# A change to a kernel

A Trainium2 kernel in raw Bass for eight cores. Each change is traced through the code before it is run; then its result is given, and at the end why.

## The inputs

From the reference program:

~~~python
D_MODEL = 1024
BATCH = 8
SEQ = 8192
DEPTH = 1
MIX_WIDTH = D_MODEL
POOL_WIDTH = MIX_WIDTH // 2
POOL_WINDOWS = (2, 4, 8, 16)
N_POOL_GROUPS = len(POOL_WINDOWS)
POOL_GROUP = POOL_WIDTH // N_POOL_GROUPS
HGRN_WIDTH = MIX_WIDTH - POOL_WIDTH
HGRN_HEAD_DIM = 128
HGRN_HEADS = HGRN_WIDTH // HGRN_HEAD_DIM
CHUNK = 64
D_FF = 2816
EPS = 1e-6
IN_COLS = POOL_WIDTH + 5 * HGRN_WIDTH
kernel_name = "hybrid_pool_hgrn2_macaron_encoder"
def setup_inputs(seed: int = 0) -> dict:
    key = jax.random.key(seed)
    ks = jax.random.split(key, 20)
    f32 = jnp.float32
    def nrm(k, shape, fan_in):
        return jax.random.normal(k, shape, f32) * (fan_in ** -0.5)
    def gain(k, shape):
        return 1.0 + 0.02 * jax.random.normal(k, shape, f32)
    return {
        "x": jax.random.normal(ks[0], (BATCH, SEQ, D_MODEL), f32),
        "norm_ffn1": gain(ks[1], (DEPTH, D_MODEL)),
        "w_ffn1_gate": nrm(ks[2], (DEPTH, D_MODEL, D_FF), D_MODEL),
        "w_ffn1_up": nrm(ks[3], (DEPTH, D_MODEL, D_FF), D_MODEL),
        "w_ffn1_down": nrm(ks[4], (DEPTH, D_FF, D_MODEL), D_FF),
        "norm_mix": gain(ks[5], (DEPTH, D_MODEL)),
        "w_in": nrm(ks[6], (DEPTH, D_MODEL, IN_COLS), D_MODEL),
        "pool_w": nrm(ks[7], (DEPTH, N_POOL_GROUPS, POOL_GROUP, POOL_GROUP), POOL_GROUP),
        "pool_scale": gain(ks[8], (DEPTH, POOL_WIDTH)),
        "hgrn_lb": 0.1 * jax.random.normal(ks[9], (2, DEPTH + 1, HGRN_WIDTH), f32),
        "hgrn_gnorm": gain(ks[10], (DEPTH, HGRN_HEAD_DIM)),
        "w_out": nrm(ks[11], (DEPTH, MIX_WIDTH, D_MODEL), MIX_WIDTH),
        "norm_ffn2": gain(ks[12], (DEPTH, D_MODEL)),
        "w_ffn2_gate": nrm(ks[13], (DEPTH, D_MODEL, D_FF), D_MODEL),
        "w_ffn2_up": nrm(ks[14], (DEPTH, D_MODEL, D_FF), D_MODEL),
        "w_ffn2_down": nrm(ks[15], (DEPTH, D_FF, D_MODEL), D_FF),
        "norm_final": gain(ks[16], (D_MODEL,)),
    }
~~~

## The kernel

This version passes the check below. Parts that the changes do not touch are left out, as marked.

~~~python
import numpy as np
from contextlib import ExitStack
import concourse.bass as bass
import concourse.mybir as mybir
from concourse.bass_utils import run_bass_kernel_spmd
F32 = mybir.dt.float32
BF16 = mybir.dt.bfloat16
AF = mybir.ActivationFunctionType
ALU = mybir.AluOpType
D = 1024
DFF = 2816
NF = DFF // 128
NK = D // 128
SEQ = 8192
NCORES = 8
# ... lines 16 to 31 stand in the diff
        deps = []
        for k in r:
            x = self.lw.get(k)
            if x is not None:
                deps.append(x)
        for k in w:
            x = self.lw.get(k)
            if x is not None:
# ... lines 40 to 73 stand in the diff
            key = ("dma", op.dma) if op.dma is not None else ("eng", op.eng)
            need = {}
            for d_ in op.deps:
                if d_.val > need.get(d_.semkey, 0):
                    need[d_.semkey] = d_.val
            ws = []
            wd = waited.setdefault(op.eng, {})
            for sk, v in need.items():
                if wd.get(sk, 0) >= v:
                    continue
                wd[sk] = v
                ws.append((sk, v))
            op.waits = ws
            if op.needs_inc:
                cnt[key] = cnt.get(key, 0) + (16 if op.dma is not None else 1)
                op.semkey = key
                op.val = cnt[key]
        return list(cnt.keys())
    def emit(self, nc, es):
        keys = self.finalize()
# ... lines 94 to 100 left out
        def run(eng_name):
            def body(e):
                for op in per.get(eng_name, []):
                    for sk, v in op.waits:
                        e.wait_ge(sems[sk], v)
                    if op.fn is None:
                        continue
                    ins = op.fn(e)
                    if op.needs_inc:
                        ins.then_inc(sems[op.semkey], 16 if op.dma is not None else 1)
            return body
        block.sync(run("sp"))
        block.scalar(run("act"))
# ... lines 114 to 119 stand in the diff
    rc = np.zeros((3, 4, 128), np.float32)
    for g, w in enumerate(POOL_WINDOWS):
        full = np.zeros((Sv, Sv), np.float32)
        cnts = np.zeros(Sv, np.float32)
# ... lines 124 to 129 left out
        for var in range(3):
            c = var
            rc[var, g] = 1.0 / cnts[c * 128:(c + 1) * 128]
            for pos in range(3):
                sc = c + pos - 1
                if 0 <= sc < 3:
                    B[var, pos, g] = full[sc * 128:(sc + 1) * 128, c * 128:(c + 1) * 128]
    return B, rc
def _consts():
    ident = np.eye(128, dtype=np.float32)
# ... lines 140 to 144 left out
    scanm[:, 0::128] = 0.0
    B, rc = _pool_tables()
    Bl = np.ascontiguousarray(B.reshape(36, 128, 128).transpose(1, 0, 2)).reshape(128, 36 * 128)
    rcl = np.ascontiguousarray(rc.reshape(1, 12 * 128))
# ... lines 149 to 155 stand in the diff
        self.esz = 4 if dt == F32 else 2
        assert off % 4 == 0
        nb = (nelem * self.esz + 3) // 4 * 4
        assert off + nb <= ARENA_BYTES, ("arena overflow", off, nb)
        a = arena[:, off // 4:(off + nb) // 4]
        if dt != F32:
            a = a.bitcast(BF16)
        self.ap = a[:, 0:nelem]
    def pg(self, e0=0, n=None):
        if n is None:
            n = self.nelem - e0
        b0 = self.off + e0 * self.esz
        b1 = self.off + (e0 + n) * self.esz - 1
        return [("pg", i) for i in range(b0 // PAGE, b1 // PAGE + 1)]
class Carver:
    def __init__(self, arena, start, end=ARENA_BYTES):
        self.arena, self.off, self.end = arena, start, end
    def tile(self, nelem, dt):
        t = T_(self.arena, self.off, nelem, dt)
        nb = nelem * t.esz
# ... lines 176 to 182 stand in the diff
    nc = bass.Bass("TRN2", target_bir_lowering=False)
    def din(name, shape):
        return nc.dram_tensor(name, shape, F32, kind="ExternalInput").ap()
    skind = "ExternalOutput" if debug else "Internal"
    def dscr(name, shape, dt):
        return nc.dram_tensor(name, shape, dt, kind=skind).ap()
    x_d = din("x", [S, D])
    wg_d = [din("wg1", [D, DFF]), din("wg2", [D, DFF])]
    wu_d = [din("wu1", [D, DFF]), din("wu2", [D, DFF])]
    wd_d = [din("wd1", [DFF, D]), din("wd2", [DFF, D])]
    win_d = din("win", [D, 3072])
    wout_d = din("wout", [D, D])
    poolw_d = din("poolw", [4, 128, 128])
    nw_d = din("nw", [4, D])
# ... lines 197 to 199 left out
    ident_d = din("c_ident", [128, 128])
# ... lines 201 to 205 left out
    out_d = nc.dram_tensor("out", [S, D], F32, kind="ExternalOutput").ap()
    H_d = dscr("H", [S, D], F32)
    REC_d = [dscr("REC0", [NCH, 128, 1536], BF16), dscr("REC1", [NCH, 128, 1536], BF16)]
    VV_d = dscr("VV", [NCH, 128, 512], BF16)
# ... lines 210 to 221 stand in the diff
    EPS_AP = EPS_T[:]
    stt = sb("stt", [128, 64], F32)
    lbt = sb("lbt", [128, 16], F32)
# ... lines 225 to 383 stand in the diff
        WINv = WIN.ap.rearrange("p (k c) -> p k c", k=NK)
        srcv = win_d.rearrange("(k p) c -> p k c", p=128)
        for pc in range(6):
            wl = []
            for k in range(NK):
                wl += WIN.pg(k * 3072 + pc * 512, 512)
            P.add("pool", lambda e, pc=pc: e.dma_start(out=WINv[:, :, pc * 512:(pc + 1) * 512], in_=srcv[:, :, pc * 512:(pc + 1) * 512]),
                  w=wl, dma=("WIN", pc))
        nwt = cv.tile(D, F32)
        P.add("sp", lambda e: e.dma_start(out=nwt.ap, in_=nw_d[1:2, :].rearrange("a d -> (a d)").partition_broadcast(128)),
              w=nwt.pg() + [("nwt",)], dma=("nwt", "p2", 0))
# ... lines 395 to 411 left out
        ht = [cv.tile(D, F32) for _ in range(4)]
        xn = [cv.tile(D, BF16) for _ in range(2)]
# ... lines 414 to 416 left out
        qs = [[cv.tile(512, F32) for _ in range(4)] for _ in range(2)]
        RST = [cv.tile(4 * 1536, BF16) for _ in range(2)]
# ... lines 419 to 422 left out
        gtmp = [cv.tile(512, F32) for _ in range(2)]
        junk2 = cv.tile(D, BF16)
        NHT = 4
        def rst_pg(d, c, kk_, n):
            return RST[d].pg(((c * 3 + kk_) * 4 + n) * 128, 128)
        def load_h(b):
            for i in range(4):
# ... lines 430 to 436 stand in the diff
            return cnt[0]
        u = uT[0]
        uv = u.ap.rearrange("p (k t) -> p k t", k=NK)
        def norm_stage(b):
            tiles = [b * 4 + i for i in range(4)]
            for ti in tiles:
                xa, xs, col = ht[ti % NHT], xn[ti % 2], 8 + ti % 4
                sq = stt[:, col:col + 1]
                P.add("act", lambda e, xa=xa, sq=sq: e.activation(out=junk2.ap, in_=xa.ap, func=AF.Square, accum_out=sq),
                      r=xa.pg(), w=junk2.pg() + [("st", col)])
            for ti in tiles:
                col = 8 + ti % 4
                sq, rs = stt[:, col:col + 1], stt[:, 32 + col:33 + col]
# ... lines 450 to 453 left out
        def xn_op(ti):
            xa, xs, col = ht[ti % NHT], xn[ti % 2], 8 + ti % 4
            rs = stt[:, 32 + col:33 + col]
            P.add("dve", lambda e, xa=xa, xs=xs, rs=rs: e.scalar_tensor_tensor(out=xs.ap, in0=xa.ap, scalar=rs, in1=nwt.ap, op0=ALU.mult, op1=ALU.mult),
                  r=xa.pg() + [("st", 32 + col), ("nwt",)], w=xs.pg())
        def unit_T(b, i):
            ti = b * 4 + i
            xs = xn[ti % 2]
            bk = 6 + (ti % 2)
            pv = banks[bk][:].bitcast(BF16).rearrange("p (k t) -> p k t", k=NK)
# ... lines 464 to 466 left out
            wl = []
# ... lines 468 to 473 left out
        def unit_tok(b, c0, kind, i):
            bk = nb_() % 2
# ... lines 476 to 650 left out
    def phase3():
        cv = Carver(arena, OFF_WC)
# ... lines 653 to 674 left out
        NR = 4
# ... lines 676 to 682 left out
        hl = [cv.tile(D, F32) for _ in range(4)]
# ... lines 684 to 688 left out
        def run_dir(d):
            order = list(range(NCH)) if d == 0 else list(range(NCH - 1, -1, -1))
            fwd = (d == 0)
            P.add("pool", lambda e: e.memset(St.ap, 0.0), w=St.pg())
            bA = 0
# ... lines 694 to 697 left out
            def ld_rec(i):
                c = order[i]
                sl = i % NR
                P.add("sp", lambda e, c=c, sl=sl: e.dma_start(out=rec[sl].ap, in_=REC_d[d][c]),
                      r=[("dram", "REC%d" % d, c // 4)], w=rec[sl].pg(), dma=("rec", sl))
                P.add("sp", lambda e, c=c, sl=sl: e.dma_start(out=vv[sl].ap, in_=VV_d[c]),
                      r=[("dram", "VV", c // 4)], w=vv[sl].pg(), dma=("vv", sl))
            def ld_b(i):
                c = order[i]
                s3 = i % 3
                s4 = i % 4
                P.add("sp", lambda e, c=c, s3=s3: e.dma_start(out=obl[s3].ap, in_=OB_d[c]), r=[("dram", "OB", c)], w=obl[s3].pg(), dma=("obl", s3))
                P.add("sp", lambda e, c=c, s4=s4: e.dma_start(out=gl[s4].ap, in_=G_d[c]), r=[("dram", "G", c // 4)], w=gl[s4].pg(), dma=("gl", s4))
                lo, hi = max(c - 1, 0), min(c + 1, NCH - 1)
                zv = zl[s3].ap.rearrange("p (j f) -> p j f", j=3)
                P.add("sp", lambda e, lo=lo, hi=hi, c=c, zv=zv: e.dma_start(
                    out=zv[:, lo - c + 1:hi - c + 2, :], in_=Z_d[lo:hi + 1].rearrange("c p f -> p c f")),
                    r=[("dram", "Z", lo // 4), ("dram", "Z", hi // 4)], w=zl[s3].pg(), dma=("zl", s3))
            def ld_h(i):
# ... lines 717 to 723 stand in the diff
                vvv = vv[sl].ap.rearrange("p (n v) -> p n v", n=4)
                return sl, rv, vvv
            def A1_pe(i):
                sl, rv, vvv = views(i)
                pA = banks[bA][:].rearrange("p (n t) -> p n t", n=4)
                bS = bSs[i % 2]
                pS = banks[bS][:].rearrange("p (n t) -> p n t", n=4)
                for n in range(4):
                    P.add("pe", lambda e, pA=pA, rv=rv, n=n: e.matmul(pA[:, n, :], lhsT=rv[:, 1, n, :], rhs=rv[:, 0, n, :], start=True, stop=True),
                          r=rec[sl].pg(), w=BK(bA))
                for n in range(4):
                    P.add("pe", lambda e, pS=pS, rv=rv, vvv=vvv, n=n: e.matmul(pS[:, n, :], lhsT=rv[:, 2, n, :], rhs=vvv[:, n, :], start=True, stop=True),
                          r=rec[sl].pg() + vv[sl].pg(), w=BK(bS))
# ... lines 737 to 752 left out
            def A2_pso(i):
                c = order[i]
                sl, rv, vvv = views(i)
# ... lines 756 to 794 left out
            def PP1(i):
# ... lines 796 to 807 left out
                pl = pooledT[i % 2]
# ... lines 809 to 811 left out
            def PP2(i):
                pl = pooledT[i % 2]
# ... lines 814 to 832 left out
            def S6(i):
                c = order[i]
                s4 = i % 4
                mt = mixT[i % 3]
                mtv = mt.ap.rearrange("p (k t) -> p k t", k=NK)
                h = hl[s4]
                for half in range(2):
                    bk = 6 + half
                    for k in range(NK):
                        P.add("pe", lambda e, bk=bk, k=k, half=half, mtv=mtv: e.matmul(
                            banks[bk][:, :], lhsT=mtv[:, k, :], rhs=WOv[:, k, half * 512:(half + 1) * 512], start=(k == 0), stop=(k == NK - 1)),
                            r=mt.pg(k * 128, 128) + WO.pg(k * D + half * 512, 512), w=BK(bk))
                    hh = h.ap[:, half * 512:(half + 1) * 512]
# ... lines 846 to 852 stand in the diff
                ld_b(0)
            for k in range(-1, NCH + 4):
                if k >= 0 and ok(k + 3):
# ... lines 856 to 881 left out
                    A2_pso(k)
        if 3 in phases:
            run_dir(1)
# ... lines 885 to 903 stand in the diff
    return nc
def _prep_shared(inp):
    ident, maskf, maskb, scanm, Bl, rcl = _consts()
    f = lambda a: np.ascontiguousarray(np.asarray(a, dtype=np.float32))
    hl = f(inp["hgrn_lb"]).reshape(2, 2, 4, 128).transpose(3, 0, 1, 2).reshape(128, 16)
    psc = f(inp["pool_scale"]).reshape(4, 128).T
    nw = np.stack([f(inp["norm_ffn1"])[0], f(inp["norm_mix"])[0], f(inp["norm_ffn2"])[0], f(inp["norm_final"])], 0)
    return {
# ... lines 912 to 914 left out
        "nw": f(nw), "lbp": f(hl), "psc": f(psc), "gn": f(inp["hgrn_gnorm"]).reshape(1, 128),
        "c_ident": ident, "c_maskf": maskf, "c_maskb": maskb, "c_scanm": scanm, "c_bmat": Bl, "c_rc": rcl,
    }
_NC_CACHE = {}
def kernel(**inputs):
    x = np.asarray(inputs["x"], dtype=np.float32)
    B, S, _ = x.shape
    shared = _prep_shared(inputs)
    if S not in _NC_CACHE:
# ... lines 924 to 930 left out
    res = run_bass_kernel_spmd(nc, in_maps, core_ids=list(range(B)))
    return np.stack([np.asarray(r["out"], dtype=np.float32) for r in res.results], 0)
~~~

## The check

Each version is built for the chip and then run in the instruction-level simulator with its race detector on. The run must end, and the outputs must be finite and agree with the reference within bounds. A version can fail by a data race, a semaphore race, a deadlock, NaN or inf, wrong values, a read of memory that it has not written, or a refusal by the build. The simulator fills memory that was never written with NaN and refuses most reads of bytes that still belong to an earlier tile.

## Change 1, to the kernel above

~~~diff
--- before.py
+++ after.py
@@ -16,16 +16,26 @@
 EPS = 1e-6
 POOL_WINDOWS = (2, 4, 8, 16)
 class _Op:
-    __slots__ = ("eng", "fn", "deps", "dma", "needs_inc", "semkey", "val", "waits")
+    __slots__ = ("eng", "fn", "deps", "order", "dma", "needs_inc", "semkey", "val", "waits", "dur", "key", "kb", "seq", "left", "succ", "ready", "t0")
+LAT = 0.12
+DMA_LAT = 1.9
+DMA_RATE = 270.0
 class Prog:
-    COMPUTE = ("pe", "act", "dve", "pool")
     def __init__(self):
-        self.ops = []
+        self.segs = []
         self.lw = {}
         self.rd = {}
-    def add(self, eng, fn, r=(), w=(), dma=None):
+        self.n = 0
+        self.key = 0.0
+    def segment(self, scheduled):
+        self.segs.append((scheduled, []))
+    def add(self, eng, fn, r=(), w=(), dma=None, dur=0.3, key=None, kb=0):
         op = _Op()
         op.eng, op.fn, op.dma = eng, fn, dma
+        op.dur, op.kb = dur, kb
+        op.key = self.key if key is None else key
+        op.seq = self.n
+        self.n += 1
         op.needs_inc = False
         op.semkey = None
         op.val = 0
@@ -40,34 +50,94 @@
                 deps.append(x)
             rr = self.rd.get(k)
             if rr:
-                for v in rr.values():
-                    if isinstance(v, list):
-                        deps.extend(v)
-                    else:
-                        deps.append(v)
-        for k in r:
-            rr = self.rd.setdefault(k, {})
-            if dma is not None:
-                rr.setdefault("_dma", []).append(op)
-            else:
-                rr[eng] = op
+                deps.extend(rr)
         for k in w:
             self.lw[k] = op
-            self.rd[k] = {}
-        dd = []
+            self.rd[k] = []
+        for k in r:
+            rr = self.rd.setdefault(k, [])
+            if not rr or rr[-1] is not op:
+                rr.append(op)
+        dd, od = [], []
         seen = set()
         for d_ in deps:
             if d_ is op or id(d_) in seen:
                 continue
             seen.add(id(d_))
+            od.append(d_)
             if d_.eng == "pe" and eng == "pe" and d_.dma is None and dma is None:
                 continue
             d_.needs_inc = True
             dd.append(d_)
         op.deps = dd
-        self.ops.append(op)
+        op.order = od
+        self.segs[-1][1].append(op)
         return op
+    def schedule(self, ops):
+        inside = set(id(o) for o in ops)
+        for o in ops:
+            o.succ = []
+            o.ready = 0.0
+        heaps = {}
+        free = {}
+        for o in ops:
+            n = 0
+            for d_ in o.order:
+                if id(d_) in inside:
+                    d_.succ.append(o)
+                    n += 1
+            o.left = n
+            if o.eng not in heaps:
+                heaps[o.eng] = ([], [])
+                free[o.eng] = 0.0
+            if n == 0:
+                heapq_push(heaps[o.eng][0], (0.0, o.seq, o))
+        engs = sorted(heaps.keys())
+        dma_free = 0.0
+        out = []
+        while True:
+            best, be = None, None
+            for e in engs:
+                pend, av = heaps[e]
+                if av:
+                    t = free[e]
+                elif pend:
+                    t = max(free[e], pend[0][0])
+                else:
+                    continue
+                if best is None or t < best:
+                    best, be = t, e
+            if be is None:
+                break
+            pend, av = heaps[be]
+            while pend and pend[0][0] <= best + 1e-9:
+                _, _, o = heapq_pop(pend)
+                heapq_push(av, (o.key, o.seq, o))
+            _, _, o = heapq_pop(av)
+            o.t0 = best
+            if o.dma is not None:
+                free[be] = best + o.dur
+                st = max(dma_free, best)
+                dma_free = st + o.kb / DMA_RATE * 1.024
+                fin = dma_free + DMA_LAT
+            else:
+                free[be] = best + o.dur
+                fin = best + o.dur
+            out.append(o)
+            for s in o.succ:
+                lat = 0.0 if (s.eng == o.eng and o.dma is None) else LAT
+                s.ready = max(s.ready, fin + lat)
+                s.left -= 1
+                if s.left == 0:
+                    heapq_push(heaps[s.eng][0], (s.ready, s.seq, s))
+        assert len(out) == len(ops), (len(out), len(ops))
+        self.span = max(free.values())
+        return out
     def finalize(self):
+        ops = []
+        for scheduled, seg in self.segs:
+            ops.extend(self.schedule(seg) if scheduled else seg)
+        self.ops = ops
         cnt = {}
         waited = {}
         for op in self.ops:
@@ -114,6 +184,34 @@
         block.vector(run("dve"))
         block.gpsimd(run("pool"))
         block.tensor(run("pe"))
+def heapq_push(h, x):
+    i = len(h)
+    h.append(x)
+    while i > 0:
+        p = (i - 1) >> 1
+        if h[p][:2] <= x[:2]:
+            break
+        h[i] = h[p]
+        i = p
+    h[i] = x
+def heapq_pop(h):
+    top = h[0]
+    x = h.pop()
+    n = len(h)
+    if n:
+        i = 0
+        while True:
+            c = 2 * i + 1
+            if c >= n:
+                break
+            if c + 1 < n and h[c + 1][:2] < h[c][:2]:
+                c += 1
+            if x[:2] <= h[c][:2]:
+                break
+            h[i] = h[c]
+            i = c
+        h[i] = x
+    return top
 def _pool_tables():
     Sv = 384
     B = np.zeros((3, 3, 4, 128, 128), np.float32)
@@ -149,7 +247,7 @@
     return ident, maskf, maskb, scanm, Bl, rcl
 PAGE = 256
 ARENA_BYTES = 204 * 1024
-OFF_WA, OFF_WB, OFF_WC, OFF_WORK = 0, 44 * 1024, 88 * 1024, 132 * 1024
+OFF_WC = 88 * 1024
 class T_:
     def __init__(self, arena, off, nelem, dt):
         self.off, self.nelem, self.dt = off, nelem, dt
@@ -176,7 +274,7 @@
         self.off += (nb + PAGE - 1) // PAGE * PAGE
         assert self.off <= self.end, ("carver overflow", self.off, self.end)
         return t
-def build(S, debug=False, phases=(1, 2, 3, 4, 5), ffn_nt=2):
+def build(S, debug=False, phases=(1, 2, 3, 4, 5)):
     assert S % 512 == 0
     NCH = S // 128
     NB2 = S // 512
@@ -210,12 +308,15 @@
     G_d = dscr("G", [NCH, 128, 512], F32)
     Z_d = dscr("Z", [NCH, 128, 512], BF16)
     OB_d = dscr("OB", [NCH, 128, 512], F32)
+    WGU_d = [nc.dram_tensor("WGU%d" % i, [11, 7, 128, 1024], BF16, kind="Internal").ap() for i in range(2)]
+    WDN_d = [nc.dram_tensor("WDN%d" % i, [4, 7, 128, 1408], BF16, kind="Internal").ap() for i in range(2)]
     P = Prog()
     es = ExitStack()
     def sb(name, shape, dt):
         return es.enter_context(nc.sbuf_tensor(name, shape, dt))
     arena = sb("arena", [128, ARENA_BYTES // 4], F32)
     ident = sb("ident", [128, 128], BF16)
+    identf = sb("identf", [128, 128], F32)
     expT = sb("expT", [128, 2 * 4 * NCH], F32)
     expTv = expT[:].rearrange("p (d n c) -> p d n c", d=2, n=4)
     EPS_T = sb("eps_t", [128, 8], F32)
@@ -225,159 +326,330 @@
     lbs = sb("lbs", [128, 32], F32)
     psct = sb("psct", [128, 4], F32)
     banks = [es.enter_context(nc.psum_tensor("bank%d" % i, [128, 512], F32)) for i in range(8)]
-    WA = T_(arena, OFF_WA, NK * DFF, BF16)
-    WB = T_(arena, OFF_WB, NK * DFF, BF16)
-    WC = T_(arena, OFF_WC, NF * D, BF16)
-    WAv = WA.ap.rearrange("p (k f) -> p k f", k=NK)
-    WBv = WB.ap.rearrange("p (k f) -> p k f", k=NK)
-    WCv = WC.ap.rearrange("p (f d) -> p f d", f=NF)
+    P.segment(False)
     P.add("pool", lambda e: e.memset(EPS_AP[:, 0:1], EPS), w=[("epsap",)])
     P.add("pool", lambda e: e.memset(EPS_AP[:, 1:8], -0.5), w=[("epsap",)])
     P.add("pool", lambda e: e.dma_start(out=ident[:], in_=ident_d), w=[("ident",)], dma="ident")
+    P.add("sp", lambda e: e.dma_start(out=identf[:], in_=ident_d), w=[("identf",)], dma="identf")
     def BK(i):
         return [("bank", i)]
-    def load_ffn_w(li, which):
-        if "g" in which:
-            for pc in range(4):
-                for (T, dstv, src, nm) in ((WA, WAv, wg_d[li], "WA"), (WB, WBv, wu_d[li], "WB")):
-                    srcv = src.rearrange("(k p) f -> p k f", p=128)
-                    c0, c1 = pc * 704, (pc + 1) * 704
-                    wl = []
-                    for k in range(NK):
-                        wl += T.pg(k * DFF + c0, 704)
-                    P.add("pool", lambda e, dstv=dstv, srcv=srcv, c0=c0, c1=c1: e.dma_start(out=dstv[:, :, c0:c1], in_=srcv[:, :, c0:c1]),
-                          w=wl, dma=(nm, pc))
-        if "d" in which:
-            srcv = wd_d[li].rearrange("(f p) d -> p f d", p=128)
-            for pc in range(2):
-                f0, f1 = pc * 11, (pc + 1) * 11
-                P.add("pool", lambda e, srcv=srcv, f0=f0, f1=f1: e.dma_start(out=WCv[:, f0:f1, :], in_=srcv[:, f0:f1, :]),
-                      w=WC.pg(f0 * D, 11 * D), dma=("WC", pc))
-    def rms_ops(tagp, col, x_ap, x_pg, junk_ap, junk_pg, out_ap, out_pg, nwrow, n=D):
-        sq = stt[:, col:col + 1]
-        rs = stt[:, 32 + col:33 + col]
-        k1, k2 = ("st", col), ("st", 32 + col)
-        P.add("act", lambda e: e.activation(out=junk_ap, in_=x_ap, func=AF.Square, accum_out=sq), r=x_pg, w=junk_pg + [k1])
-        P.add("pool", lambda e: e.tensor_scalar(out=rs, in0=sq, scalar1=1.0 / n, scalar2=EPS, op0=ALU.mult, op1=ALU.add),
-              r=[k1], w=[k2])
-        P.add("pool", lambda e: e.tensor_tensor(out=rs, in0=rs, in1=EPS_AP[:, 1:2], op=ALU.pow), r=[k2, ("epsap",)], w=[k2])
-        P.add("dve", lambda e: e.scalar_tensor_tensor(out=out_ap, in0=x_ap, scalar=rs, in1=nwrow, op0=ALU.mult, op1=ALU.mult),
-              r=x_pg + [k2, ("nwt",)], w=out_pg)
-    def ffn_phase(tagp, src_d, src_nm, dst_d, dst_nm, nw_i, final_i, stcol):
-        cv = Carver(arena, OFF_WORK)
-        nwt = cv.tile(2 * D, F32)
-        nwv = nwt.ap.rearrange("p (a d) -> p a d", a=2)
-        P.add("sp", lambda e: e.dma_start(out=nwv[:, 0, :], in_=nw_d[nw_i:nw_i + 1, :].rearrange("a d -> (a d)").partition_broadcast(128)),
-              w=nwt.pg(0, D) + [("nwt",)], dma=("nwt", tagp, 0))
+    def DK(nm, ti):
+        return [("dram", nm, ti, c) for c in range(8)]
+    def ffn_phase(li, src_d, src_nm, dst_d, dst_nm, nw_i, final_i, stcol):
+        tag = "f%d" % li
+        TB = 1024
+        NBK = S // TB
+        cv = Carver(arena, 0)
+        HB = [[cv.tile(11 * 512, BF16) for _ in range(2)] for _ in range(2)]
+        HT1, HT2, HT4 = [cv.tile(11 * 512, BF16) for _ in range(3)]
+        XB = cv.tile(4 * 2048, BF16)
+        XBv = XB.ap.rearrange("p (i j k t) -> p i j k t", i=2, j=2, k=4)
+        XT = [cv.tile(2048, BF16) for _ in range(3)]
+        NSLOT = 10
+        RING = [cv.tile(1408, BF16) for _ in range(NSLOT)]
+        ER = [cv.tile(512, F32) for _ in range(6)]
+        CR = [cv.tile(512, F32) for _ in range(4)]
+        SG = [cv.tile(512, BF16) for _ in range(4)]
+        RES = [cv.tile(2048, F32) for _ in range(2)]
+        XIN = [cv.tile(D, F32) for _ in range(2)]
+        XS = [cv.tile(D, BF16) for _ in range(2)]
+        NWT = cv.tile(D, F32)
+        STG = [RES[1], cv.tile(2048, F32)]
+        cnt = {"slot": 0, "e": 0, "c": 0, "sg": 0, "stg": 0, "tb": 0, "xin": 0, "xs": 0, "alt": 0, "st": 0}
+        def nxt(nm, n):
+            v = cnt[nm] % n
+            cnt[nm] += 1
+            return v
+        def xq(i, j):
+            return XB.pg((i * 2 + j) * 2048, 2048)
+        P.key = -100.0
+        P.add("sp", lambda e: e.dma_start(out=NWT.ap, in_=nw_d[nw_i:nw_i + 1, :].rearrange("a d -> (a d)").partition_broadcast(128)),
+              w=NWT.pg() + [("nwt",)], dma=("nwt", tag), kb=512)
         if final_i is not None:
-            P.add("sp", lambda e: e.dma_start(out=nwv[:, 1, :], in_=nw_d[final_i:final_i + 1, :].rearrange("a d -> (a d)").partition_broadcast(128)),
-                  w=nwt.pg(D, D) + [("nwt",)], dma=("nwt", tagp, 1))
-        NX = 3 * ffn_nt
-        xt = [cv.tile(D, F32) for _ in range(NX)]
-        xn = [cv.tile(D, BF16) for _ in range(2)]
-        xnT = [cv.tile(NK * 128 * ffn_nt, BF16) for _ in range(2)]
-        hT = cv.tile(NF * 128 * ffn_nt, BF16)
-        sg = [cv.tile(128 * ffn_nt, BF16) for _ in range(2)]
-        TW = 128 * ffn_nt
-        blocks = []
-        t0 = 0
-        ntiles = S // 128
-        while t0 < ntiles:
-            n = min(ffn_nt, ntiles - t0)
-            blocks.append((t0, n))
-            t0 += n
-        gtile = [0]
-        def do_load(b):
-            tb, n = blocks[b]
-            for i in range(n):
-                ti = tb + i
-                xa = xt[ti % NX]
-                P.add("sp", lambda e, xa=xa, ti=ti: e.dma_start(out=xa.ap, in_=src_d[ti * 128:(ti + 1) * 128, :]),
-                      r=[("dram", src_nm, ti)], w=xa.pg(), dma=("xt", tagp, ti % NX))
-        def do_norm(b):
-            tb, n = blocks[b]
-            for i in range(n):
-                ti = tb + i
-                xa = xt[ti % NX]
-                xs = xn[ti % 2]
-                rms_ops(tagp, stcol + ti % 4, xa.ap, xa.pg(), xs.ap, xs.pg(), xs.ap, xs.pg(), nwv[:, 0, :])
-        def do_transpose(b):
-            tb, n = blocks[b]
-            xT = xnT[b % 2]
-            xTv = xT.ap.rearrange("p (k t) -> p k t", k=NK)
-            for i in range(n):
-                ti = tb + i
-                xs = xn[ti % 2]
-                bk = 6 + (ti % 2)
-                pv = banks[bk][:].bitcast(BF16).rearrange("p (k t) -> p k t", k=NK)
-                for k in range(NK):
-                    P.add("pe", lambda e, pv=pv, xs=xs, k=k: e.transpose(out=pv[:, k, :], in_=xs.ap[:, k * 128:(k + 1) * 128], identity=ident[:]),
-                          r=xs.pg(k * 128, 128) + [("ident",)], w=BK(bk))
+            NWF = cv.tile(D, F32)
+            P.add("sp", lambda e: e.dma_start(out=NWF.ap, in_=nw_d[final_i:final_i + 1, :].rearrange("a d -> (a d)").partition_broadcast(128)),
+                  w=NWF.pg(), dma=("nwf", tag), kb=512)
+        def copy_f(eng, out_ap, out_pg, in_ap, in_pg, dur, key):
+            if eng == "act":
+                P.add("act", lambda e: e.activation(out=out_ap, in_=in_ap, func=AF.Copy), r=in_pg, w=out_pg, dur=dur, key=key)
+            else:
+                P.add(eng, lambda e: e.tensor_copy(out=out_ap, in_=in_ap), r=in_pg, w=out_pg, dur=dur, key=key)
+        def tt(eng, out_ap, out_pg, a_ap, a_pg, b_ap, b_pg, op, dur, key):
+            P.add(eng, lambda e: e.tensor_tensor(out=out_ap, in0=a_ap, in1=b_ap, op=op), r=a_pg + b_pg, w=out_pg, dur=dur, key=key)
+        def chain(bk, lhs, lhs_pg, rhs, rhs_pg, start, key):
+            def f(e):
+                ins = None
+                n = len(lhs)
+                for k in range(n):
+                    ins = e.matmul(banks[bk][:, :], lhsT=lhs[k], rhs=rhs[k], start=(start and k == 0), stop=(k == n - 1), skip_group_check=True)
+                return ins
+            P.add("pe", f, r=lhs_pg + rhs_pg, w=BK(bk), dur=len(lhs) * 0.2158, key=key)
+        def norm_tile(b, tt_, key):
+            ti = b * 8 + tt_
+            xi = XIN[nxt("xin", 2)]
+            xs = XS[nxt("xs", 2)]
+            col = stcol + nxt("st", 4)
+            sq, rs = stt[:, col:col + 1], stt[:, 32 + col:33 + col]
+            P.add("sp", lambda e: e.dma_start(out=xi.ap, in_=src_d[ti * 128:(ti + 1) * 128, :]),
+                  r=DK(src_nm, ti), w=xi.pg(), dma=("xin", tag, XIN.index(xi)), kb=512, dur=0.1, key=key - 8)
+            P.add("act", lambda e: e.activation(out=xs.ap, in_=xi.ap, func=AF.Square, accum_out=sq), r=xi.pg(), w=xs.pg() + [("st", col)], dur=1.1, key=key)
+            P.add("pool", lambda e: e.tensor_scalar(out=rs, in0=sq, scalar1=1.0 / D, scalar2=EPS, op0=ALU.mult, op1=ALU.add),
+                  r=[("st", col)], w=[("st", 32 + col)], dur=0.2, key=key)
+            P.add("pool", lambda e: e.tensor_tensor(out=rs, in0=rs, in1=EPS_AP[:, 1:2], op=ALU.pow),
+                  r=[("st", 32 + col), ("epsap",)], w=[("st", 32 + col)], dur=0.85, key=key)
+            P.add("dve", lambda e: e.scalar_tensor_tensor(out=xs.ap, in0=xi.ap, scalar=rs, in1=NWT.ap, op0=ALU.mult, op1=ALU.mult),
+                  r=xi.pg() + [("st", 32 + col), ("nwt",)], w=xs.pg(), dur=1.29, key=key)
+            bk = 6 + nxt("tb", 2)
+            pv = banks[bk][:].bitcast(BF16).rearrange("p (k t) -> p k t", k=8)
+            def ftr(e):
+                ins = None
+                for k in range(8):
+                    ins = e.transpose(out=pv[:, k, :], in_=xs.ap[:, k * 128:(k + 1) * 128], identity=ident[:])
+                return ins
+            P.add("pe", ftr, r=xs.pg() + [("ident",)], w=BK(bk), dur=0.6, key=key)
+            j, q = tt_ // 4, tt_ % 4
+            for i in range(2):
+                outv = XBv[:, i, j, :, q * 128:(q + 1) * 128]
                 wl = []
-                for k in range(NK):
-                    wl += xT.pg(k * TW + i * 128, 128)
-                P.add("act", lambda e, pv=pv, xTv=xTv, i=i: e.activation(out=xTv[:, :, i * 128:(i + 1) * 128], in_=pv, func=AF.Copy),
-                      r=BK(bk), w=wl)
-        def do_gateup(b, mid_hook):
-            tb, n = blocks[b]
-            ntok = n * 128
-            xT = xnT[b % 2]
-            xTv = xT.ap.rearrange("p (k t) -> p k t", k=NK)
-            hTv = hT.ap.rearrange("p (f t) -> p f t", f=NF)
-            for f in range(NF):
-                if f == NF // 2 and mid_hook is not None:
-                    mid_hook()
-                pg_, pu_ = banks[f % 2], banks[2 + f % 2]
-                for (W, Wv, pp, bki) in ((WA, WAv, pg_, f % 2), (WB, WBv, pu_, 2 + f % 2)):
-                    for k in range(NK):
-                        P.add("pe", lambda e, pp=pp, Wv=Wv, k=k, f=f, xTv=xTv, ntok=ntok: e.matmul(
-                            pp[:, 0:ntok], lhsT=Wv[:, k, f * 128:(f + 1) * 128], rhs=xTv[:, k, 0:ntok], start=(k == 0), stop=(k == NK - 1)),
-                            r=xT.pg(k * TW, ntok) + W.pg(k * DFF + f * 128, 128), w=BK(bki))
-                sgt = sg[f % 2]
-                P.add("act", lambda e, sgt=sgt, pg_=pg_, ntok=ntok: e.activation(out=sgt.ap[:, 0:ntok], in_=pg_[:, 0:ntok], func=AF.Silu),
-                      r=BK(f % 2), w=sgt.pg())
-                P.add("dve", lambda e, sgt=sgt, pu_=pu_, f=f, hTv=hTv, ntok=ntok: e.tensor_tensor(
-                    out=hTv[:, f, 0:ntok], in0=pu_[:, 0:ntok], in1=sgt.ap[:, 0:ntok], op=ALU.mult),
-                    r=sgt.pg() + BK(2 + f % 2), w=hT.pg(f * TW, ntok))
-        def do_down(b):
-            tb, n = blocks[b]
-            hTv = hT.ap.rearrange("p (f t) -> p f t", f=NF)
-            for i in range(n):
-                ti = tb + i
-                xa = xt[ti % NX]
-                for half in range(2):
-                    j = gtile[0]
-                    gtile[0] += 1
-                    bk = 4 + j % 2
-                    pd_ = banks[bk]
-                    for f in range(NF):
-                        P.add("pe", lambda e, pd_=pd_, f=f, i=i, half=half: e.matmul(
-                            pd_[:, :], lhsT=hTv[:, f, i * 128:(i + 1) * 128], rhs=WCv[:, f, half * 512:(half + 1) * 512],
-                            start=(f == 0), stop=(f == NF - 1)),
-                            r=hT.pg(f * TW + i * 128, 128) + WC.pg(f * D + half * 512, 512), w=BK(bk))
-                    xh = xa.ap[:, half * 512:(half + 1) * 512]
-                    P.add("dve", lambda e, pd_=pd_, xh=xh: e.scalar_tensor_tensor(
-                        out=xh, in0=pd_[:, :], scalar=0.5, in1=xh, op0=ALU.mult, op1=ALU.add),
-                        r=BK(bk) + xa.pg(half * 512, 512), w=xa.pg(half * 512, 512))
-                if final_i is not None:
-                    xs = xn[ti % 2]
-                    rms_ops(tagp, stcol + 4 + ti % 4, xa.ap, xa.pg(), xs.ap, xs.pg(), xa.ap, xa.pg(), nwv[:, 1, :])
-                P.add("sp", lambda e, xa=xa, ti=ti: e.dma_start(out=dst_d[ti * 128:(ti + 1) * 128, :], in_=xa.ap),
-                      r=xa.pg(), w=[("dram", dst_nm, ti)], dma=("xt", tagp, ti % NX))
-        nb = len(blocks)
-        do_load(0)
-        if nb > 1:
-            do_load(1)
-        do_norm(0)
-        do_transpose(0)
-        for b in range(nb):
-            if b + 2 < nb:
-                do_load(b + 2)
-            hook = (lambda b=b: do_norm(b + 1)) if b + 1 < nb else None
-            do_gateup(b, hook)
-            if b + 1 < nb:
-                do_transpose(b + 1)
-            do_down(b)
+                for k in range(4):
+                    wl += XB.pg((i * 2 + j) * 2048 + k * 512 + q * 128, 128)
+                inv = pv[:, i * 4:(i + 1) * 4, :]
+                copy_f("act" if nxt("alt", 2) == 0 else "dve", outv, wl, inv, BK(bk), 0.62, key)
+        def norm_adds(key):
+            q = lambda i, j: XBv[:, i, j].rearrange("p k t -> p (k t)")
+            T1, T2, T4 = [t.ap for t in XT]
+            p1, p2, p4 = [t.pg() for t in XT]
+            tt("dve", T1, p1, q(0, 1), xq(0, 1), q(0, 0), xq(0, 0), ALU.subtract, 1.25, key)
+            tt("dve", T2, p2, q(1, 1), xq(1, 1), T1, p1, ALU.subtract, 1.25, key)
+            tt("dve", T4, p4, q(1, 0), xq(1, 0), T2, p2, ALU.subtract, 1.25, key)
+            tt("dve", q(0, 1), xq(0, 1), q(1, 1), xq(1, 1), q(0, 1), xq(0, 1), ALU.subtract, 1.25, key)
+        def prep(dram, f1, f2, k1, k2, kk, sl, off, key):
+            n = kk * 128
+            si = nxt("stg", 2)
+            st = STG[si]
+            v = st.ap.rearrange("p (q n) -> p q n", q=4)
+            srcv = dram.rearrange("(k p) f -> p k f", p=128)
+            for qi, (f, k) in enumerate(((f1, k1), (f1, k2), (f2, k1), (f2, k2))):
+                P.add("sp", lambda e, qi=qi, f=f, k=k: e.dma_start(
+                    out=v[:, qi, 0:n].rearrange("p (k c) -> p k c", k=kk), in_=srcv[:, k:k + kk, f * 128:(f + 1) * 128]),
+                    w=st.pg(qi * 512, n), dma=("stg", tag, si, qi), kb=kk * 64, dur=0.1, key=key - 20)
+            A11, A12, A21, A22 = [(v[:, qi, 0:n], st.pg(qi * 512, n)) for qi in range(4)]
+            o = [(RING[x].ap[:, off:off + n], RING[x].pg(off, n)) for x in sl]
+            d1, d2 = 0.17 + n / 960.0, 0.2 + n / 420.0
+            da = 0.2 + n / 1200.0
+            dc = 0.12 + n / 1900.0
+            copy_f("act", o[0][0], o[0][1], A11[0], A11[1], da, key)
+            copy_f("act", o[1][0], o[1][1], A12[0], A12[1], da, key)
+            copy_f("act", o[6][0], o[6][1], A22[0], A22[1], da, key)
+            tt("pool", o[5][0], o[5][1], A11[0], A11[1], A21[0], A21[1], ALU.subtract, d2, key)
+            tt("dve", A21[0], A21[1], A21[0], A21[1], A22[0], A22[1], ALU.add, d1, key)
+            copy_f("dve", o[2][0], o[2][1], A21[0], A21[1], dc, key)
+            tt("dve", A21[0], A21[1], A21[0], A21[1], A11[0], A11[1], ALU.subtract, d1, key)
+            copy_f("act", o[3][0], o[3][1], A21[0], A21[1], da, key)
+            tt("pool", o[4][0], o[4][1], A12[0], A12[1], A21[0], A21[1], ALU.subtract, d2, key)
+        def ring_save(b, sl, dram, dk, key, n):
+            if NBK > 1:
+                for pi in range(7):
+                    s_ = RING[sl[pi]]
+                    P.add("sp", lambda e, s_=s_, pi=pi: e.dma_start(out=dram[pi], in_=s_.ap[:, 0:n]),
+                          r=s_.pg(0, n), w=[("wd",) + dk + (pi,)], dma=("ring", sl[pi]), kb=n // 4, dur=0.1, key=key + pi)
+        def ring_fetch(b, sl, dram, dk, key, n):
+            for pi in range(7):
+                s_ = RING[sl[pi]]
+                P.add("sp", lambda e, s_=s_, pi=pi: e.dma_start(out=s_.ap[:, 0:n], in_=dram[pi]),
+                      r=[("wd",) + dk + (pi,)], w=s_.pg(0, n), dma=("ring", sl[pi]), kb=n // 4, dur=0.1, key=key - 22 + pi)
+        def gateup_group(b, i, key):
+            dk = ("gu", li, i)
+            dram = WGU_d[li][i]
+            sl = [nxt("slot", NSLOT) for _ in range(7)]
+            if b == 0:
+                for (W, off) in ((wg_d[li], 0), (wu_d[li], 512)):
+                    prep(W, i, 11 + i, 0, 4, 4, sl, off, key - 14)
+                ring_save(b, sl, dram, dk, key, 1024)
+            else:
+                ring_fetch(b, sl, dram, dk, key, 1024)
+            r_ = (b * 11 + i) % 3
+            xrhs = [
+                (XBv[:, 0, 0], xq(0, 0)), (XBv[:, 1, 0], xq(1, 0)), (XT[0].ap.rearrange("p (k t) -> p k t", k=4), XT[0].pg()),
+                (XT[1].ap.rearrange("p (k t) -> p k t", k=4), XT[1].pg()), (XBv[:, 1, 1], xq(1, 1)), (XBv[:, 0, 1], xq(0, 1)),
+                (XT[2].ap.rearrange("p (k t) -> p k t", k=4), XT[2].pg()),
+            ]
+            step = 8 * 0.2158
+            ban = [(r_, (r_ + 1) % 3, (r_ + 2) % 3), (3 + r_, 3 + (r_ + 1) % 3, 3 + (r_ + 2) % 3)]
+            k0 = key
+            def mm(m, pi, bk, start, pos):
+                s_ = RING[sl[pi]]
+                lhs = [s_.ap[:, m * 512 + k * 128:m * 512 + (k + 1) * 128] for k in range(4)]
+                x, xp = xrhs[pi]
+                chain(bk, lhs, s_.pg(m * 512, 512), [x[:, k, :] for k in range(4)], xp, start, k0 + pos * step + m * 0.86)
+            def ecopy(bk, pos):
+                t = ER[nxt("e", 6)]
+                copy_f("act", t.ap, t.pg(), banks[bk][:, :], BK(bk), 0.6, k0 + pos * step)
+                return t
+            sgs = {}
+            def fin(m, bk, et, ci, cj, pos):
+                ky = k0 + pos * step
+                if et is not None:
+                    c = CR[nxt("c", 4)]
+                    tt("dve", c.ap, c.pg(), banks[bk][:, :], BK(bk), et.ap, et.pg(), ALU.add, 0.69, ky)
+                    s_ap, s_pg = c.ap, c.pg()
+                else:
+                    s_ap, s_pg = banks[bk][:, :], BK(bk)
+                if m == 0:
+                    g = SG[nxt("sg", 4)]
+                    sgs[(ci, cj)] = g
+                    P.add("act", lambda e: e.activation(out=g.ap, in_=s_ap, func=AF.Silu), r=s_pg, w=g.pg(), dur=0.6, key=ky)
+                else:
+                    g = sgs[(ci, cj)]
+                    hb = HB[ci][cj]
+                    eng = "dve" if et is None else "pool"
+                    tt(eng, hb.ap[:, i * 512:(i + 1) * 512], hb.pg(i * 512, 512), s_ap, s_pg, g.ap, g.pg(), ALU.mult, 0.69 if eng == "dve" else 1.3, ky)
+            e1, e2, e5 = {}, {}, {}
+            for m in range(2):
+                mm(m, 0, ban[m][0], True, 0)
+                e1[m] = ecopy(ban[m][0], 0)
+            for m in range(2):
+                mm(m, 1, ban[m][1], True, 1)
+                fin(m, ban[m][1], e1[m], 0, 0, 1)
+            for m in range(2):
+                mm(m, 2, ban[m][2], True, 2)
+                e5[m] = ecopy(ban[m][2], 2)
+            for m in range(2):
+                mm(m, 3, ban[m][0], False, 3)
+                e2[m] = ecopy(ban[m][0], 3)
+            for m in range(2):
+                mm(m, 4, ban[m][2], False, 4)
+                fin(m, ban[m][2], e2[m], 0, 1, 4)
+            for m in range(2):
+                mm(m, 5, ban[m][0], False, 5)
+                fin(m, ban[m][0], e5[m], 1, 1, 5)
+            for m in range(2):
+                mm(m, 6, ban[m][0], False, 6)
+                fin(m, ban[m][0], None, 1, 0, 6)
+            ky = k0 + 7 * step
+            s0 = slice(i * 512, (i + 1) * 512)
+            hv = lambda t: (t.ap[:, s0], t.pg(i * 512, 512))
+            B11, B12, B21, B22 = hv(HB[0][0]), hv(HB[0][1]), hv(HB[1][0]), hv(HB[1][1])
+            T1, T2, T4 = hv(HT1), hv(HT2), hv(HT4)
+            tt("dve", T1[0], T1[1], B12[0], B12[1], B11[0], B11[1], ALU.subtract, 0.43, ky)
+            tt("dve", T2[0], T2[1], B22[0], B22[1], T1[0], T1[1], ALU.subtract, 0.43, ky)
+            tt("dve", T4[0], T4[1], B21[0], B21[1], T2[0], T2[1], ALU.subtract, 0.43, ky)
+            tt("dve", B12[0], B12[1], B22[0], B22[1], B12[0], B12[1], ALU.subtract, 0.43, ky)
+        def down_group(b, g, key):
+            dk = ("dn", li, g)
+            dram = WDN_d[li][g]
+            sl = [nxt("slot", NSLOT) for _ in range(7)]
+            if b == 0:
+                for (k, kk) in ((0, 4), (4, 4), (8, 3)):
+                    prep(wd_d[li], g, 4 + g, k, 11 + k, kk, sl, k * 128, key - 14)
+                ring_save(b, sl, dram, dk, key, 1408)
+            else:
+                ring_fetch(b, sl, dram, dk, key, 1408)
+            res = RES[0] if b == 0 else RES[g % 2]
+            resv = res.ap.rearrange("p (t h c) -> p t h c", t=8, h=2)
+            rpg = []
+            for dh in range(2):
+                pl = []
+                for t in range(8):
+                    pl += res.pg((t * 2 + dh) * 128, 128)
+                rpg.append(pl)
+            for dh in range(2):
+                c0 = (dh * 4 + g) * 128
+                P.add("sp", lambda e, dh=dh, c0=c0: e.dma_start(
+                    out=resv[:, :, dh, :], in_=src_d[b * 1024:(b + 1) * 1024, c0:c0 + 128].rearrange("(t p) c -> p t c", p=128)),
+                    r=[("dram", src_nm, b * 8 + t, dh * 4 + g) for t in range(8)], w=rpg[dh], dma=("res", tag, RES.index(res), dh), kb=512, dur=0.1, key=key - 10)
+            xrhs = [HB[0][0], HB[1][0], HT1, HT2, HB[1][1], HB[0][1], HT4]
+            step = 11 * 0.2158
+            k0 = key
+            r_ = g % 3
+            s3 = 0 if g % 2 == 0 else 3
+            bA, bB, bC = s3 + r_, s3 + (r_ + 1) % 3, s3 + (r_ + 2) % 3
+            def mm(pi, bk, start, pos):
+                s_ = RING[sl[pi]]
+                x = xrhs[pi]
+                chain(bk, [s_.ap[:, k * 128:(k + 1) * 128] for k in range(11)], s_.pg(0, 1408),
+                      [x.ap[:, k * 512:(k + 1) * 512] for k in range(11)], x.pg(), start, k0 + pos * step)
+            def ecopy(bk, pos):
+                t = ER[nxt("e", 6)]
+                copy_f("act", t.ap, t.pg(), banks[bk][:, :], BK(bk), 0.6, k0 + pos * step)
+                return t
+            def fin(bk, et, ci, cj, pos):
+                ky = k0 + pos * step
+                c = CR[nxt("c", 4)]
+                if et is not None:
+                    tt("dve", c.ap, c.pg(), banks[bk][:, :], BK(bk), et.ap, et.pg(), ALU.add, 0.69, ky)
+                else:
+                    copy_f("act", c.ap, c.pg(), banks[bk][:, :], BK(bk), 0.6, ky)
+                tb = 6 + nxt("tb", 2)
+                def ftr(e):
+                    ins = None
+                    for t in range(4):
+                        ins = e.transpose(out=banks[tb][:, t * 128:(t + 1) * 128], in_=c.ap[:, t * 128:(t + 1) * 128], identity=identf[:])
+                    return ins
+                P.add("pe", ftr, r=c.pg() + [("identf",)], w=BK(tb), dur=0.5, key=ky)
+                rv = resv[:, 4 * cj:4 * cj + 4, ci, :]
+                rp = []
+                for t in range(4 * cj, 4 * cj + 4):
+                    rp += res.pg((t * 2 + ci) * 128, 128)
+                P.add("dve", lambda e: e.scalar_tensor_tensor(
+                    out=rv, in0=banks[tb][:, :].rearrange("p (t c) -> p t c", t=4), scalar=0.5, in1=rv, op0=ALU.mult, op1=ALU.add),
+                    r=BK(tb) + rp, w=rp, dur=0.72, key=ky)
+            mm(0, bA, True, 0)
+            e1 = ecopy(bA, 0)
+            mm(1, bB, True, 1)
+            fin(bB, e1, 0, 0, 1)
+            mm(2, bC, True, 2)
+            e5 = ecopy(bC, 2)
+            mm(3, bA, False, 3)
+            e2 = ecopy(bA, 3)
+            mm(4, bC, False, 4)
+            fin(bC, e2, 0, 1, 4)
+            mm(5, bA, False, 5)
+            fin(bA, e5, 1, 1, 5)
+            mm(6, bA, False, 6)
+            fin(bA, None, 1, 0, 6)
+            o_d = H_d
+            for dh in range(2):
+                c0 = (dh * 4 + g) * 128
+                P.add("sp", lambda e, dh=dh, c0=c0: e.dma_start(
+                    out=o_d[b * 1024:(b + 1) * 1024, c0:c0 + 128].rearrange("(t p) c -> p t c", p=128), in_=resv[:, :, dh, :]),
+                    r=rpg[dh], w=[("dram", "H", b * 8 + t, dh * 4 + g) for t in range(8)],
+                    dma=("res", tag, RES.index(res), dh), kb=512, dur=0.1, key=k0 + 8 * step)
+        def final_tile(ti, key):
+            xi = XIN[nxt("xin", 2)]
+            xs = XS[nxt("xs", 2)]
+            col = stcol + 4 + nxt("st", 4)
+            sq, rs = stt[:, col:col + 1], stt[:, 32 + col:33 + col]
+            P.add("sp", lambda e: e.dma_start(out=xi.ap, in_=H_d[ti * 128:(ti + 1) * 128, :]),
+                  r=DK("H", ti), w=xi.pg(), dma=("xin", tag, XIN.index(xi)), kb=512, dur=0.1, key=key - 5)
+            P.add("act", lambda e: e.activation(out=xs.ap, in_=xi.ap, func=AF.Square, accum_out=sq), r=xi.pg(), w=xs.pg() + [("st", col)], dur=1.1, key=key)
+            P.add("pool", lambda e: e.tensor_scalar(out=rs, in0=sq, scalar1=1.0 / D, scalar2=EPS, op0=ALU.mult, op1=ALU.add),
+                  r=[("st", col)], w=[("st", 32 + col)], dur=0.2, key=key)
+            P.add("pool", lambda e: e.tensor_tensor(out=rs, in0=rs, in1=EPS_AP[:, 1:2], op=ALU.pow),
+                  r=[("st", 32 + col), ("epsap",)], w=[("st", 32 + col)], dur=0.85, key=key)
+            P.add("dve", lambda e: e.scalar_tensor_tensor(out=xi.ap, in0=xi.ap, scalar=rs, in1=NWF.ap, op0=ALU.mult, op1=ALU.mult),
+                  r=xi.pg() + [("st", 32 + col)] + NWF.pg(), w=xi.pg(), dur=1.29, key=key)
+            P.add("sp", lambda e: e.dma_start(out=out_d[ti * 128:(ti + 1) * 128, :], in_=xi.ap),
+                  r=xi.pg(), w=[("dram", "out", ti, 0)], dma=("xin", tag, XIN.index(xi)), kb=512, dur=0.1, key=key)
+        GU, DN = 11 * 12.1, 4 * 16.6
+        for t_ in range(8):
+            norm_tile(0, t_, t_ * 0.1 - 30)
+        norm_adds(-20)
+        for b in range(NBK):
+            base = b * (GU + DN)
+            for i in range(11):
+                gateup_group(b, i, base + i * 12.1)
+                if final_i is not None and b > 0 and 1 <= i <= 8:
+                    final_tile((b - 1) * 8 + i - 1, base + i * 12.1)
+            if b + 1 < NBK:
+                for t_ in range(8):
+                    norm_tile(b + 1, t_, base + GU + t_ * 5)
+                norm_adds(base + GU + 45)
+            for g in range(4):
+                down_group(b, g, base + GU + g * 16.6)
+        if final_i is not None:
+            for t_ in range(8):
+                final_tile((NBK - 1) * 8 + t_, NBK * (GU + DN))
     def phase2():
         cv = Carver(arena, 0)
         WIN = cv.tile(NK * 3072, BF16)
@@ -430,7 +702,7 @@
                 ti = b * 4 + i
                 xa = ht[ti % NHT]
                 P.add("sp", lambda e, xa=xa, ti=ti: e.dma_start(out=xa.ap, in_=H_d[ti * 128:(ti + 1) * 128, :]),
-                      r=[("dram", "H", ti)], w=xa.pg(), dma=("ht", ti % NHT))
+                      r=DK("H", ti), w=xa.pg(), dma=("ht", ti % NHT))
         cnt = [0]
         def nb_():
             cnt[0] += 1
@@ -717,7 +989,7 @@
                 c = order[i]
                 s4 = i % 4
                 P.add("sp", lambda e, c=c, s4=s4: e.dma_start(out=hl[s4].ap, in_=H_d[c * 128:(c + 1) * 128, :]),
-                      r=[("dram", "H", c)], w=hl[s4].pg(), dma=("hl", s4))
+                      r=DK("H", c), w=hl[s4].pg(), dma=("hl", s4))
             def views(i):
                 sl = i % NR
                 rv = rec[sl].ap.rearrange("p (k n t) -> p k n t", k=3, n=4)
@@ -846,7 +1118,7 @@
                     P.add("dve", lambda e, bk=bk, hh=hh: e.tensor_tensor(out=hh, in0=banks[bk][:, :], in1=hh, op=ALU.add),
                           r=BK(bk) + h.pg(half * 512, 512), w=h.pg(half * 512, 512))
                 P.add("sp", lambda e, h=h, c=c: e.dma_start(out=H_d[c * 128:(c + 1) * 128, :], in_=h.ap),
-                      r=h.pg(), w=[("dram", "H", c)], dma=("hl", s4))
+                      r=h.pg(), w=DK("H", c), dma=("hl", s4))
             for i in range(min(3, NCH)):
                 ld_rec(i)
             if fwd:
@@ -885,19 +1157,17 @@
         if 4 in phases:
             run_dir(0)
     if 1 in phases:
-        load_ffn_w(0, "gd")
-        ffn_phase("p1", x_d, "x", H_d, "H", 0, None, 0)
+        P.segment(True)
+        ffn_phase(0, x_d, "x", H_d, "H", 0, None, 0)
+    P.segment(False)
     if 2 in phases:
         phase2()
     if 3 in phases or 4 in phases:
-        if 5 in phases:
-            load_ffn_w(1, "g")
         phase3()
     if 5 in phases:
-        if not (3 in phases or 4 in phases):
-            load_ffn_w(1, "g")
-        load_ffn_w(1, "d")
-        ffn_phase("p4", H_d, "H", out_d, "out", 2, 3, 24)
+        P.segment(True)
+        ffn_phase(1, H_d, "H", out_d, "out", 2, 3, 16)
+    P.segment(False)
     P.add("sp", None, r=[k for k in P.lw.keys() if k[0] == "dram"])
     P.emit(nc, es)
     es.close()
~~~

### Trace

1. Hunks.
- `Prog`: segments; `rd` becomes a list; `op.order` added; `schedule` reorders ops; `finalize` numbers semaphores in the new order.
- Heap helpers; `OFF_WA/WB/WORK` and `ffn_nt` removed.
- DRAM `WGU_d` [11,7,128,1024], `WDN_d` [4,7,128,1408]; SBUF `identf` fp32.
- `ffn_phase` rewritten: seven-product scheme, banks 0-5 for chains, 6-7 for transposes, `RING` of 10 slots, `STG`, `RES`, `stt` columns from `stcol`.
- Keys of `H` split by `DK` into 8 column keys in phases 2, 3.
- Driver: scheduled segments, `stcol` 16 for the second FFN.

2. Tracker. `add` collects the last writer for reads, and the last writer plus all readers for writes. `schedule` releases an op only when `left == 0` over `op.order`, which keeps PE-PE edges, so the emitted order is topological and `d_.val` is set before `finalize` reads it. PE-PE edges carry no wait; the Trainium skill, PSUM, states that matmuls start and complete in program order, so the increment on the last instruction of `chain` and `ftr` covers the group. The removed `load_ffn_w`, `rms_ops` and `do_*` blocks carried only tracker-derived waits. One topological order for all engines leaves no cycle.

3. Arena space, per partition in bytes. HB 4×11264 = 45056; HT 33792; XB 16384; XT 12288; RING 10×2816 = 28160; ER 12288; CR 8192; SG 4096; RES 16384; XIN 8192; XS 4096; NWT 4096; second STG 8192. Sum 201216; with `NWF` 205312. Every size is a multiple of 256. Limit 204×1024 = 208896, so the `Carver` assert holds with 3584 spare.

4. Whole SBUF. Arena 208896, ident 256, identf 512, expT 2·4·64·4 = 2048, eps 32, stt 256, lbt 64, lbs 128, psct 16: 212208. The Trainium skill, SBUF, gives about 208 KiB usable; about 600 bytes remain before any allocator padding, which is not printed.

5. DMA semaphores: can two DMAs be in flight on one key, with a waiter on the first?
- `("ring", s)`: at b=0, i=0, slots 0-6; i=1 takes 7,8,9,0,1,2,3. The save of slot 0 reads `pg(0,1024)`; the next `prep` writes those pages and waits on it; the next save follows those writes. At b≥1 `ring_fetch` writes pages that the previous save read or the previous fetch wrote, so it waits directly.
- `("stg", tag, si, qi)`: each load overwrites the pages of the former; with kk=3, `pg(qi*512, 384)` still overlaps.
- `("res", tag, idx, dh)`: load, four `fin` updates, store, next load (WAR). A 128-column fp32 piece is 512 bytes, two whole pages, so dh=0 and dh=1 share none.
- `("xin", ...)`: load, compute, store, next load, all on `xi.pg()`.
The semaphore suspicion closes on these page edges. The FFN keys number about 10 + 15 + 16; the table's allocation is left out.

6. `STG[0]` is `RES[1]`. `prep` runs only for b=0, where `res = RES[0] if b == 0`; from b=1, g=1 the load into `RES[1]` waits on the last prep readers through pages.

7. DRAM. `WGU` keys `("wd","gu",li,i,pi)` order save before fetch; all 1024 (or 1408 = 512+512+384) columns of the seven slots are written by `prep`. In the second FFN `src_d` and `o_d` are both `H_d`. `norm_tile(b)` reads `DK("H", ti)` before `down_group(b)` in program order, so the store waits (WAR). Group g loads and stores columns g and 4+g only. `final_tile((b-1)*8+i-1)` reads tiles finished by `down_group(b-1)`; the last 8 run after the loop, tiles 56-63. The final `sp` op's filter `k[0] == "dram"` includes `("dram","out",ti,0)`.

8. `norm_tile(b+1)` and `norm_adds` precede `down_group(b)`: they write XB/XT, which down never reads (`xrhs` there is HB/HT), after WAR on the gate-up chains. XB is filled for i 0-1, j 0-1, q 0-3: complete. `xin` counter: b=0 uses 8; final and norm tiles alternate XIN 0/1 with page edges.

9. `stt` columns. First FFN: 0-3 and 32-35. Second: norm 16-19 / 48-51, final 20-23 / 52-55, inside 64, keyed `("st", col)`. Phase 2 prints 8-11; other uses are left out. `nw_i` 0, 2 and `final_i` 3 match `nw`.

10. Algebra. Weights: o0=A11, o1=A12, o6=A22, o5=A11−A21=S3, o2=A21+A22=S1, o3=S1−A11=S2, o4=A12−S2=S4. `tt("pool", o[5]...)` reads `A21` before DVE overwrites it, by WAR. Activations: T1=B12−B11, T2=B22−T1, T4=B21−T2, B12 slot becomes B22−B12=T3, after T1 read it. Products: P1=A11B11, A12B21, S1T1, S2T2, S4B22, S3T3, A22T4.
- C11 = bank B + e1 = A12B21+A11B11.
- bank A after pos 3: U2=P1+S2T2 (e2). C12 = S1T1+S4B22+U2.
- After pos 5: U3; C22 = U3+e5 (S1T1).
- C21 = U3+A22(B21−T2). The standard form uses U3−A22(T2−B21), the same.
`prep` maps f to the row index and k to the contraction index; XB's i selects k-chunks `i*4..`; HB[ci][cj] holds f chunk i or 11+i, matching down's `k, 11+k`; output columns `dh*4+g` match `g, 4+g`.

11. PSUM accumulation. Banks: `r_` permutes 0-2 for gate, 3-5 for up. Pos 0 opens bank A with `start=True`; pos 3, 5, 6 add with `start=False` after `stop=True` and after reads. The Trainium skill, PSUM, states that the last flag has no effect, bits stay set until another first matmul on that bank, and a synchronised mid-group read is allowed. No other `start` hits bank A inside a group: the next group's start is a later writer of `BK`. Down: g=0 banks 0,1,2; g=1 4,5,3; g=3 3,4,5. `skip_group_check=True` is a new argument whose handling is not printed.

12. Bank collisions between readers. Two reads of one key get no edge. In `norm_tile`, the two `copy_f` calls take `"act" if nxt("alt", 2) == 0 else "dve"`: for tile 0, i=0 goes to ACT reading `pv[:, 0:4, :]` of bank 6, i=1 to DVE reading `pv[:, 4:8, :]` of bank 6. Both have `r=BK(bk)` and wait only on `ftr`. Their write pages differ: XB element offsets 0 and 4096 plus k·512, 256 bytes each. Nothing orders them, and both start on the same increment. Step 11's page warns that a ScalarE read with a VectorE read on one bank and quadrant collides, even at disjoint columns. The removed `do_transpose` used one ACT copy. This recurs on all 64 tiles, both FFNs, unless the detector counts only read-write pairs.

13. Other bank readers. Gate-up: each read of a bank is separated from the next by a PE write that waits on it (ecopy, mm, fin). The `res` update reads `tb` alone on DVE. No further pair.

14. Operands. Pool ops in `prep` read fp32 SBUF; `fin` selects `"dve" if et is None`, so Pool never sees PSUM. DVE ops take one PSUM input. The fp32 transpose writes fp32 with fp32 `identf`, loaded on `sp` without cast. `e1`, `e2`, `e5` use ER slots 0-5 per group; ring of 6 fits, and in down `e1` is consumed long before reuse. SG is consumed by m=1 immediately.

15. Precision. bf16 sums T2, T4, S2, S4 enlarge rounding by a small factor on a branch scaled 0.5; the bounds are not printed, so wrong values remain possible.

16. Weighing. Step 12 is the one unordered pair, reached at the first tile on every schedule, and bank conflicts are counted as races. Behind it stand SBUF margin (step 4) and precision (step 15), both unproven. The forecast is a PSUM bank conflict on bank 6 between the ACT and DVE copies; a pass follows if read-read pairs go unflagged.

Verdict before the run: it fails with a data race (chance of passing: 45 in 100).

### Result

The version failed with a data race.

~~~text
PsumBankConflict: PSUM bank conflict (core 0): DVE READ(bank6) and the earlier Activation READ(bank6) both use PSUM bank 6, partitions 0-31, and nothing orders them: the earlier instruction is Activation instruction #5 and engine DVE is only synchronized with Activation instructions through #2.
Prior Instruction I-8968 : ACT Activation out=[dt.bfloat16@arena_set+39424:[[104448, 128], [512, 4], [1, 128]]] in=[dt.bfloat16@bank6_set:[[1024, 128], [1, 512]], 0, 1, 0] func=ActivationFunctionType.Copy  update:S[s16]++1
Current Instruction I-20425 : DVE TensorCopy out=[dt.bfloat16@arena_set+43520:[[104448, 128], [512, 4], [1, 128]]] in=[dt.bfloat16@bank6_set+512:[[1024, 128], [1, 512]]]  update:S[s17]++1
~~~

## Trying a fix

Step 12 found this: Activation's earlier copy writes arena offset 39424, `i=0`, and DVE's `TensorCopy` writes 43520, `i=1`; both read bank 6. One engine must take both copies of a tile. Tile parity supplies that and keeps the balance; step 13's other readers need nothing.

~~~diff
--- before.py
+++ after.py
@@ -415,5 +415,5 @@
                     wl += XB.pg((i * 2 + j) * 2048 + k * 512 + q * 128, 128)
                 inv = pv[:, i * 4:(i + 1) * 4, :]
-                copy_f("act" if nxt("alt", 2) == 0 else "dve", outv, wl, inv, BK(bk), 0.62, key)
+                copy_f("act" if tt_ % 2 == 0 else "dve", outv, wl, inv, BK(bk), 0.62, key)
         def norm_adds(key):
             q = lambda i, j: XBv[:, i, j].rearrange("p k t -> p (k t)")
~~~

Even tiles now send both copies to ACT and odd tiles to DVE, so one engine reads a transposed bank, and the next `ftr` on it waits for both copies. No space or semaphore key is added, and the order stays topological. The first fault came at tile 0, so it may hide later ones: accumulation after `stop=True`, or bf16 rounding of the seven-product sums against bounds that are not printed. Those keep the risk moderate. Chance of passing: 77 in 100.

The patched version passed the check.

The run confirms that the bank 6 conflict is gone and that nothing behind it fails the check; the patched version was not run on a chip. The patch cures the fault: both copies of a tile sit in one engine's queue, and the next PE write on that bank waits for them. Given up is the overlap of a tile's two halves on ACT and DVE. No other place needs mending, though the `"alt"` counter is now unused.

## Why change 1 failed

The deciding rule comes from the Trainium skill, PSUM: two engines on one bank and quadrant at once collide, reads against reads and disjoint columns included. The original kernel was protected because `do_transpose` read the bank with a single ACT copy. By that page a chip raises status 1004 and returns wrong read data if the copies overlap in time (not run).

The trace in hindsight. Step 12 decided it; its doubt about read-read pairs is settled, as the message flags one.

Step 5 miscounts one thing: a group has four `fin` updates, but each `("res", tag, idx, dh)` key sees only the two with `ci` equal to `dh`; the order load, updates, store, next load is unaffected.

Steps 4, 5, 9, 11 and 15 leaned on unprinted lines or bounds. The patched version keeps the space, `skip_group_check=True` and the bf16 sums, so those doubts close for the check only.

To carry over. When a change puts two engines on one PSUM bank and 32-partition quadrant, check that something orders them, reads against reads included; a dependency tracker may give two readers of one bank key no edge, and disjoint columns do not separate them.
